# A change to a kernel

A Trainium2 kernel in raw Bass. Each change is traced through the code before it is run; then its result is given, and at the end why.

## The inputs

From the reference program:

~~~python
D_MODEL = 1024
BATCH = 1
SEQ = 256
DEPTH = 2
HEAD_DIM = 64
ROPE_DIM = HEAD_DIM // 4
ROPE_THETA = 500000.0
NORM_EPS = 1e-6
Q_BLOCK = 128
SCALE = HEAD_DIM ** -0.5
NEG = -1e30
FORCE = 1e9
NSA_HEADS = 5
CMP_BLOCK = 32
CMP_STRIDE = 16
CMP_HIDDEN = 128
SLC_BLOCK = 64
SLC_TOPN = 16
WIN = 512
DSA_HEADS = 5
IDX_HEADS = 8
IDX_DIM = 32
IDX_ROPE_DIM = IDX_DIM // 4
DSA_TOPK_MAX = 256
DIL_PAIRS = ((128, 1), (512, 4), (2048, 16))
DIL_HEADS_PER_GROUP = 2
DIL_HEADS = len(DIL_PAIRS) * DIL_HEADS_PER_GROUP
DIL_KEYS = DIL_PAIRS[0][0] // DIL_PAIRS[0][1] + 1
D_MIX = (NSA_HEADS + DSA_HEADS + DIL_HEADS) * HEAD_DIM
D_FF = 2816
CONV_WIDTH = 3
IN_SPLITS = (
    NSA_HEADS * HEAD_DIM,
    HEAD_DIM, HEAD_DIM,
    HEAD_DIM, HEAD_DIM,
    HEAD_DIM, HEAD_DIM,
    3 * NSA_HEADS,
    DSA_HEADS * HEAD_DIM, HEAD_DIM, HEAD_DIM,
    IDX_HEADS * IDX_DIM, IDX_DIM, IDX_HEADS,
    DIL_HEADS * HEAD_DIM, DIL_HEADS * HEAD_DIM, DIL_HEADS * HEAD_DIM,
)
DEPTH_2 = 1
def setup_inputs(seed=0):
    out = dict(first_inputs(seed))
    for name, value in second_inputs(seed + 1).items():
        if name != "x":
            out[name + "_2"] = value
    return out
def setup_inputs(seed=0):
    import zlib
    import numpy as np
    out = dict(_drawn_inputs(seed))
    spreads = {}
    factors = {'cmp_pos': 4.847,
     'conv_b': 3.905,
     'lru_b_a_2': 64.0,
     'lru_b_x_2': 52.181,
     'hgrn_norm_2': 3.982,
     'lru_conv_b_2': 4.097}
    for name, (base, spread) in spreads.items():
        noise = np.random.default_rng([zlib.crc32(name.encode()), seed]).standard_normal(out[name].shape)
        drawn = base * np.exp(spread * noise) if base else spread * noise
        out[name] = jnp.asarray(drawn.astype(out[name].dtype))
    for name, factor in factors.items():
        out[name] = (out[name] * factor).astype(out[name].dtype)
    return out
~~~

## The kernel

This version passes the check below. Parts that the changes do not touch are left out, as marked.

~~~python
from contextlib import ExitStack
import numpy as np
import concourse.bass as bass
from concourse import mybir
F32 = mybir.dt.float32
F32R = mybir.dt.float32r
BF16 = mybir.dt.bfloat16
ALU = mybir.AluOpType
ACT = mybir.ActivationFunctionType
AX = mybir.AxisListType
D = 1024
L = 256
FF = 2816
NFT = FF // 128
NEG = -1e30
# ... lines 16 to 19 left out
PCOLS = 2624
BRANCHES = (3, 1, 0, 2)
LEVELS = (1, 2, 4, 8, 16, 32, 64)
BLOCKS = [(0, 512), (512, 512), (1024, 512), (1536, 512), (2048, 512), (2560, 64)]
C_IQ, C_IK, C_IW, C_G, C_KC, C_VC, C_KB = 0, 256, 288, 296, 312, 376, 440
C_QA, C_KS, C_KW, C_QB, C_QC, C_KD = 512, 832, 896, 960, 1280, 1664
# ... lines 26 to 44 left out
class Line:
# ... lines 46 to 57 left out
    def now(self):
        return (self.sem, self.n)
# ... lines 60 to 85 left out
def program(nc, wst, prm, msk, prm2, gains, lvl, x, out, NLAYERS=2, SECOND=True):
    ctx = ExitStack()
    with ctx:
# ... lines 89 to 92 left out
        V, A, T, G = (Line(q, sem(n)) for q, n in ((nc.vector, "s_dve"), (nc.scalar, "s_act"),
                                                    (nc.tensor, "s_pe"), (nc.gpsimd, "s_pool")))
# ... lines 95 to 100 left out
        X = sb("X", [128, 2, D])
        XN = sb("XN", [128, 2, D])
        hh = sb("hh", [128, 8, L], F32R)
        hl = sb("hl", [128, 8, L], F32R)
        prmt = sb("prmt", [128, NPRM])
        mskt = sb("mskt", [128, 9, 128], BF16)
        PQ = sb("PQ", [128, 2 * PCOLS + 22 * L])
        P = PQ[:, 0:2 * PCOLS].rearrange("p (t c) -> p t c", t=2)
        QT = PQ[:, 2 * PCOLS:].rearrange("p (j q) -> p j q", q=L)
        gb = sb("gb", [128, D])
        rl = sb("rl", [128, 2, 512])
# ... lines 112 to 114 left out
        PB = [ctx.enter_context(nc.psum_tensor(f"pb{i}", [128, 512], F32)) for i in range(8)]
        free = [None] * 8
# ... lines 117 to 119 left out
        ident = prm_("ident")
# ... lines 121 to 124 left out
        def take(n):
            a = small["n"]
            small["n"] += n
            assert small["n"] <= 1152
            return sm[:, a:a + n]
# ... lines 130 to 139 left out
        hi_t, lo_t, used = {}, {}, {}
# ... lines 141 to 165 left out
        def want(*kind):
            m = st["use"]
            st["use"] += 1
            assert plan[m][:len(kind)] == kind, (plan[m], kind)
            while st["split"] < len(plan) and st["split"] <= m + AHEAD:
                if st["split"] >= RAW and st["split"] - RAW not in released:
                    break
                split()
            assert st["split"] > m
            return m
        def parts(m, **kw):
            return whi[:, m % SPL, :], wlo[:, m % SPL, :]
        def rows_by_tokens(m, banks, k0, nk, width, first, last, hT):
            wh, wl = (w[:, 0:nk * width].rearrange("p (k c) -> p k c", k=nk) for w in parts(m))
            ah, al = hT
            def go(e, t):
                for k in range(nk):
                    T.wait(h_ready[k0 + k])
                    s = slice(t * 128, t * 128 + 128)
                    o = PB[banks[t]][:, 0:width]
                    e.matmul(o, ah[:, k0 + k, s], wh[:, k, :], start=first and k == 0, stop=False)
                    e.matmul(o, ah[:, k0 + k, s], wl[:, k, :], start=False, stop=False)
                    mm = e.matmul(o, al[:, k0 + k, s], wh[:, k, :], start=False, stop=last and k == nk - 1)
                return mm
            done = [T(lambda e: go(e, t), hi_t[m], lo_t[m], free[banks[t]] if first else None) for t in range(2)]
            used[m] = done[1]
            return done
        def rows_by_features(m, bank, hT):
            wh, wl = (w.rearrange("p (k c) -> p k c", k=8) for w in parts(m))
            ah, al = hT
            def go(e, j):
                o = PB[bank][:, j * L:j * L + L]
                s = slice(j * 128, j * 128 + 128)
                for k in range(8):
                    T.wait(h_ready[k])
                    e.matmul(o, wh[:, k, s], ah[:, k, :], start=k == 0, stop=False)
                    e.matmul(o, wh[:, k, s], al[:, k, :], start=False, stop=False)
                    mm = e.matmul(o, wl[:, k, s], ah[:, k, :], start=False, stop=k == 7)
                return mm
            T(lambda e: go(e, 0), hi_t[m], lo_t[m], free[bank])
            used[m] = T(lambda e: go(e, 1))
            return used[m]
        h_ready = [None] * 8
        def turn(src, pairs, moving, ready, gain):
            tt = {}
            for t in range(2):
                for b, bank in pairs:
                    def go(e):
                        for i in range(2):
                            o = PB[bank][:, i * L + t * 128:i * L + t * 128 + 128]
                            s = src[:, t, (2 * b + i) * 128:(2 * b + i) * 128 + 128]
                            if moving is None:
                                mm = e.transpose(o, s, ident)
                            else:
                                mm = e.matmul(o, s, moving[:, t, :], start=True, stop=True)
                        return mm
                    tt[b] = T(go, t_prm, *ready[t], free[bank])
            for b, bank in pairs:
                if gain is None:
                    both = [(slice(2 * b, 2 * b + 2), PB[bank][:, :].rearrange("p (k q) -> p k q", k=2), 1.0)]
                else:
                    both = [(2 * b + i, PB[bank][:, i * L:i * L + L], gain[:, 2 * b + i:2 * b + i + 1]) for i in range(2)]
                for o, p, g in both:
                    a = A(lambda e: e.activation(hh[:, o, :], p, ACT.Copy, scale=g), tt[b])
                for o, p, g in both:
                    v = V(lambda e: e.scalar_tensor_tensor(hl[:, o, :], p, g, hh[:, o, :].bitcast(F32),
                                                           ALU.mult, ALU.subtract), a, tt[b])
                free[bank] = v
                h_ready[2 * b] = h_ready[2 * b + 1] = v
        for i in range(2):
            rows = slice(64 - 64 * i, 128 - 64 * i)
            V(lambda e: e.memset(QT[rows, 9 + 2 * i:11 + 2 * i, :], 0.0))
            t_zero = V(lambda e: e.memset(QT[rows, 13 + i, :], 0.0))
        half = take(8)
        t_half = V(lambda e: e.memset(half, -0.5))
        nscr = [take(8), take(8)]
        norms = {"n": 0}
        def rms(ready):
# ... lines 244 to 247 left out
            for t in range(2):
                for n in range(2):
                    a[t] = A(lambda e: e.activation(E[:, 2 * t + n, :], X[:, t, 512 * n:512 * n + 512], ACT.Square,
                                                    scale=1.0 / 32, accum_out=ss[:, 2 * t + n:2 * t + n + 1]),
                             ready[t, n])
            for t in range(2):
                v = V(lambda e: e.scalar_tensor_tensor(ms[:, t:t + 1], ss[:, 2 * t:2 * t + 1], 1e-6,
                                                       ss[:, 2 * t + 1:2 * t + 2], ALU.add, ALU.add), a[t])
                g.append(G(lambda e: e.tensor_tensor(r[:, t:t + 1], ms[:, t:t + 1], half[:, 0:1], ALU.pow), v, t_half))
            return r, g
        def add_rows(tts, bank_of):
            for t in range(2):
                for n in range(2):
                    b, xs = bank_of[t, n], X[:, t, 512 * n:512 * n + 512]
                    free[b] = t_X[t, n] = V(lambda e: e.tensor_tensor(xs, xs, PB[b][:, :], ALU.add), tts[t, n])
        for t in range(2):
            dma(s_xt[t], X[:, t, :], x[0, 128 * t:128 * t + 128, :])
# ... lines 265 to 268 left out
        def norm_turn(gain, *ready):
            r, g = rms(t_X)
            diag = PT[:, 0, 0:256].rearrange("p (t c) -> p t c", t=2)
            a = [A(lambda e: e.activation(diag[:, t, :], ident, ACT.Copy, scale=r[:, t:t + 1]), g[t], t_prm)
# ... lines 273 to 275 left out
            turn(X, [(b, b) for b in range(4)], diag, [(q, *ready) for q in a], gain)
        dma(s_gb, gb[:, :], gains[0])
        def layer(l):
            base = small["n"]
            norm_turn(prm_(f"n1{l}"))
            hT = (hh, hl)
            ev = {}
# ... lines 283 to 296 stand in the diff
                ev[b] = (a, v)
            rt = [take(128) for _ in range(4)]
            def rope(c0, nh, hd, r2, cos, sin, *waits):
                n = 2 * nh * r2
                view = P[:, :, c0:c0 + nh * hd].rearrange("p t (h d) -> p t h d", d=hd)
                x1, x2 = view[:, :, :, 0:r2], view[:, :, :, r2:2 * r2]
                tb = [q[:, 0:n].rearrange("p (t h r) -> p t h r", t=2, r=r2) for q in rt]
                def tab(c):
                    return c.rearrange("p (t r) -> p t r", t=2).unsqueeze(2).broadcast_to([128, 2, nh, r2])
                before = V.now()
                for o, xx, c in ((tb[0], x1, cos), (tb[1], x2, sin), (tb[2], x2, cos), (tb[3], x1, sin)):
                    V(lambda e, o=o, xx=xx, c=c: e.tensor_tensor(o, xx, tab(c), ALU.mult), before, t_prm, *waits)
                w = V.now()
                V(lambda e: e.tensor_tensor(x1, tb[0], tb[1], ALU.subtract), w)
                return V(lambda e: e.tensor_tensor(x2, tb[2], tb[3], ALU.add), w)
            bankq = [4]
            tr_ready = {}
            evs = [0]
            def transposed(tiles, *waits):
                for n in range(0, len(tiles), 2):
# ... lines 317 to 319 left out
                    def go(e):
                        for i, (c, w, _, _) in enumerate(pair):
                            for t in range(2):
                                mm = e.transpose(PB[b][0:w, i * L + t * 128:i * L + t * 128 + 128], P[:, t, c:c + w],
                                                 ident)
                        return mm
                    tt = T(go, t_prm, *waits, free[b])
                    evs[0] += 1
                    for i, (c, w, scale, copies) in enumerate(pair):
                        for slot, r0, r1, rows in copies:
                            src, dst = PB[b][r0:r0 + rows, i * L:i * L + L], QT[r1:r1 + rows, slot, :]
                            if evs[0] % 2:
                                q = A(lambda e: e.activation(dst, src, ACT.Copy, scale=scale), tt, zeroed.get(slot))
                            else:
                                q = V(lambda e: e.tensor_scalar(dst, src, scale, None, ALU.mult), tt, zeroed.get(slot))
                            tr_ready.setdefault(slot, []).append(q)
                    free[b] = q
            def full(slot, c, scale=1.0):
                return (c, 128, scale, [(slot, 0, 0, 128)])
            R, SW, KB, KD, CT = 0, 9, 13, 15, 21
            IQ, IK, KCV, U = 15, 17, 21, 6
            causal = mskt[:, 1, :]
            z = G(lambda e: e.memset(QT[:, IK:IK + 4, :], 0.0), T.now())
            zeroed = {**{i: z for i in range(IK, IK + 4)}, **{i: t_zero for i in range(SW, SW + 6)}}
            project(0)
            w = rope(C_IQ, 9, 32, 4, prm_("cosi"), prm_("sini"), *ev[0])
            w2 = rope(C_KB, 1, 64, 8, prm_("cosh"), prm_("sinh"), *ev[0])
            gs = take(32)[:, 0:30].rearrange("p (t g) -> p t g", t=2)
            a = A(lambda e: e.activation(gs, P[:, :, C_G:C_G + 15], ACT.Exp, scale=-1.0), *ev[0])
            v = V(lambda e: e.tensor_scalar(gs, gs, 1.0, None, ALU.add), a)
            t_gs = V(lambda e: e.reciprocal(gs, gs), v)
            z = V(lambda e: e.memset(E[:, 0:2, 0:272], 0.0), V.now(), T.now(), A.now())
            project(1)
            transposed([full(IQ, C_IQ), full(IQ + 1, C_IQ + 128),
                        (C_IK, 32, 1.0, [(IK + i, 0, 32 * i, 32) for i in range(4)]), full(KCV, C_KC),
                        (C_KB, 64, 1.0, [(KB, 0, 0, 64), (KB + 1, 0, 64, 64)])], w, w2, *ev[0])
            read_keys = tr_ready.pop(KCV)
            cp = []
            for c in range(2):
                s = QT[64 * c:64 * c + 64, KCV, :]
                cp.append(V(lambda e, c=c, s=s: e.tensor_copy(E[0:64, c, 0:L], s), z, *read_keys))
                cp.append(V(lambda e, c=c, s=s: e.tensor_copy(E[64:128, c, 0:L - 1], s[:, 1:L]), z, *read_keys))
            cpos = V.now()
            for c in range(2):
                o = PT[:, c, 0:256].rearrange("p (j n) -> p j n", j=16)
                for hf in range(2):
                    sap = E[:, c, 16 * hf:16 * hf + 256].rearrange("p (n j i) -> p i j n", n=16, j=8, i=2)[:, 0, :, :]
                    pos = prm_(f"pos{l}")[:, 16 * c + 8 * hf:16 * c + 8 * hf + 8].unsqueeze(2).broadcast_to([128, 8, 16])
                    t_pos = V(lambda e: e.tensor_tensor(o[:, 8 * hf:8 * hf + 8, :], sap, pos, ALU.add), cpos, t_prm)
            project(2)
            transposed([full(U + i, C_QA + 128 * i, 0.125) for i in range(3)], *ev[1])
            w = rope(C_QA, 8, 64, 8, prm_("cosh"), prm_("sinh"), T.now(), *ev[1])
            sc, selm = shared["sc"], shared["selm"]
            tsc = V.now()
            t_index = [q for i in range(IQ, IK + 4) for q in tr_ready.pop(i)]
            nr = 0
            for t in (1, 0):
                n = 128 * (t + 1)
                for h in range(4):
                    b = 4 + (nr % 2)
                    def go(e, t=t, h=h, b=b, n=n):
                        for i in range(2):
                            mm = e.matmul(PB[b][:, i * n:i * n + n], QT[:, IQ + i, 128 * t:128 * t + 128],
                                          QT[:, IK + h, 0:n], start=True, stop=True)
                        return mm
                    tt = T(go, *t_index, free[b])
                    a = A(lambda e, b=b, n=n, nr=nr: e.activation(rl[:, nr % 2, 0:2 * n], PB[b][:, 0:2 * n], ACT.Relu,
                                                                   scale=0.0625), tt, rlf.get(nr - 2))
                    free[b] = a
                    for i in range(2):
                        wc = P[:, t, C_IW + h + 4 * i:C_IW + h + 4 * i + 1]
                        if h + i == 0:
                            tsc = V(lambda e, t=t, nr=nr, n=n, wc=wc: e.tensor_scalar(
                                sc[:, t, 0:n], rl[:, nr % 2, 0:n], wc, None, ALU.mult), a, tsc, T.now(), *ev[0])
                        else:
                            tsc = V(lambda e, t=t, nr=nr, n=n, i=i, wc=wc: e.scalar_tensor_tensor(
                                sc[:, t, 0:n], rl[:, nr % 2, i * n:i * n + n], wc, sc[:, t, 0:n], ALU.mult, ALU.add), a, tsc)
                    rlf[nr] = tsc
                    nr += 1
                tsc = V(lambda e, t=t: e.tensor_tensor(sc[:, t, 128 * t:128 * t + 128], sc[:, t, 128 * t:128 * t + 128],
                                                       causal, ALU.add), tsc, t_msk)
            rlf.clear()
# ... lines 402 to 407 stand in the diff
                       w, *ev[1])
            w = rope(C_QB + 64, 8, 64, 8, prm_("cosh"), prm_("sinh"), *ev[2])
            for c in range(2):
                m = want("raw", l, "c", c)
                def go(e):
                    w = raw[:, m % RAW, :].rearrange("p (j h) -> p j h", j=16)
                    for j in range(16):
                        mm = e.matmul(PB[7][0:16, 128 * c:128 * c + 128], PT[:, c, 16 * j:16 * j + 16], w[:, j, :],
                                      start=j == 0, stop=j == 15)
                    return mm
                tt = T(go, hi_t[m], t_pos, free[7])
                released[m] = (tt,)
                load()
            hx = take(32)
            hidden = E[0:16, 3, 0:256]
            v = V(lambda e: e.tensor_copy(hidden, PB[7][0:16, 0:256]), tt, T.now(), V.now())
            def go(e):
                for c in range(2):
                    mm = e.transpose(PB[7][:, 16 * c:16 * c + 16], hidden[:, 128 * c:128 * c + 128], ident[0:16, 0:16])
                return mm
# ... lines 428 to 430 left out
            h2, h3 = take(32), take(32)
            v = V(lambda e: e.tensor_tensor(h2, hx, hx, ALU.mult), v0)
            v = V(lambda e: e.tensor_scalar(h2, h2, 0.044715, 1.0, ALU.mult, ALU.add), v)
            v = V(lambda e: e.tensor_tensor(h2, h2, hx, ALU.mult), v)
            a = A(lambda e: e.activation(h3, h2, ACT.Tanh, scale=float(np.sqrt(2.0 / np.pi))), v)
            v = V(lambda e: e.scalar_tensor_tensor(h3, h3, 1.0, hx, ALU.add, ALU.mult), a)
            h5 = take(80)
            V(lambda e: e.tensor_scalar(h5.rearrange("p (h n) -> p h n", h=5),
# ... lines 439 to 451 stand in the diff
                for hf in range(2):
                    e.matmul(PB[7][64 * hf:64 * hf + 64, 32:48], w2p[:, 0:64], h2[:, 0:16], start=True, stop=True)
                return e.matmul(PB[7][0:80, 64:128], h5, w2p[:, 64:128], start=True, stop=True)
            tt = T(go, t_gelu, t_prm, free[7])
            kcm = take(32)
            vbd = shared["vbd"]
            v1 = V(lambda e: e.memset(kcm, 0.0), T.now())
            for i in range(2):
                kr = slice(64 * i, 64 * i + 64)
                t_kcm = V(lambda e: e.tensor_copy(kcm[kr, 16 * i:16 * i + 16], PB[7][kr, 32:48]), tt, v1)
            t_vbd = V(lambda e: e.tensor_tensor(vbd[:, :, :], PB[7][0:80, 64:128].unsqueeze(1).broadcast_to([80, 5, 64]),
                                                prm_("blk")[0:80, :].rearrange("p (h d) -> p h d", h=5), ALU.mult), tt, t_prm)
            free[7] = t_vbd
            transposed([full(R + 4 + i, C_QB + 64 + 128 * i, 0.125) for i in range(2)], w, *ev[2])
            wq, w = w, rope(C_QC + 256, 8, 64, 8, prm_("cosh"), prm_("sinh"), *ev[3])
            def go(e):
                for t in range(2):
                    for j in range(3):
                        o = 96 * t + 32 * j
                        mm = e.matmul(PB[6][:, o:o + 32], QT[:, U + j, 128 * t:128 * t + 128], kcm, start=True, stop=True)
                return mm
            tt = T(go, t_kcm, *(q for i in range(U, U + 3) for q in tr_ready.pop(i)), free[6])
            ce = take(160)
            cev = ce.rearrange("p (t h n) -> p t h n", t=2, h=5)
            cm, cd = take(10), take(10)
            cmv = cm.rearrange("p (t h) -> p t h", t=2)
            cmk = prm_("cmask").rearrange("p (t n) -> p t n", t=2).unsqueeze(2)
            free[6] = v = V(lambda e: e.tensor_tensor(
# ... lines 480 to 525 stand in the diff
            def segment(k, h, t):
                if k in (SL, WI):
                    return 21 * t + 2 * h + (k == WI), R + h // 2, C_VW if k == WI else C_VS
                if k == DI:
                    return 21 * t + 10 + h, R + 6 + h // 2, C_VD + 64 * h
                return 21 * t + 16 + h, R + (7 + h) // 2, C_VB
            cuts = {("nsa", 0): [(0, 1), (2, 3), (4,)], ("nsa", 1): [(h,) for h in range(5)],
# ... lines 533 to 539 stand in the diff
            open_banks = set()
            def segments(j):
                k, t, hs, _ = jobs[j]
                return [(q, h) for h in hs for q in ((SL, WI) if k == "nsa" else (k,))]
            def scores(j):
                k, t, hs, _ = jobs[j]
                b, n = j % 2, 128 * (t + 1)
                segs = segments(j)
                ns = len(segs)
                def go(e):
                    if k == DS:
                        mask = selm[:, t, 0:n].unsqueeze(1).broadcast_to([128, ns, n])
                    elif k == "nsa":
                        mask = causalm[:, 256 - n:256].unsqueeze(1).broadcast_to([128, ns, n])
                    else:
                        mask = dilm[:, hs[0] // 2:hs[0] // 2 + ns, 256 - n:256]
                    e.matmul(PB[b][:, 0:ns * n].rearrange("p (h n) -> p h n", h=ns), identb, mask, start=True, stop=False)
                    for i, h in enumerate(hs):
                        if k == "nsa":
                            key, w = QT[:, SW + 2 * (h % 2):SW + 2 * (h % 2) + 2, 0:n], 2 * n
                            o = PB[b][:, i * w:i * w + w].rearrange("p (s n) -> p s n", s=2)
                        else:
                            key, w = QT[:, KD + h if k == DI else KB + (7 + h) % 2, 0:n], n
                            o = PB[b][:, i * w:i * w + w]
# ... lines 564 to 569 stand in the diff
                    v = V(lambda e: e.tensor_reduce(nm[:, c:c + 1], PB[b][:, 0:3 * n], AX.X, ALU.max, negate=True), tt)
                    j_exp[j] = free[b] = A(lambda e: e.activation(E[:, j % 4, 0:3 * n], PB[b][:, 0:3 * n], ACT.Exp,
                                                                  bias=nm[:, c:c + 1], accum_out=den[:, c:c + 1]),
                                           v, e_free.get(j - 4))
                    return
                at_ = [segment(q, h, t)[0] for q, h in segs]
                step = at_[1] - at_[0] if ns > 1 else 1
                c = nm[:, at_[0]:at_[-1] + 1:step]
                v = V(lambda e: e.tensor_reduce(c, PB[b][:, 0:ns * n].rearrange("p (h n) -> p h n", n=n),
                                                AX.X, ALU.max, negate=True), tt)
                for i, s in enumerate(at_):
                    a = A(lambda e: e.activation(E[:, j % 4, i * n:i * n + n], PB[b][:, i * n:i * n + n], ACT.Exp,
                                                 bias=nm[:, s:s + 1], accum_out=den[:, s:s + 1]), v, e_free.get(j - 4))
                j_exp[j] = free[b] = a
            def normed(j):
                k, t, hs, last = jobs[j]
                n = 128 * (t + 1)
                if k == DI and t == 0:
                    c = 10 + hs[0]
                    v = V(lambda e: e.reciprocal(co[:, c:c + 1], den[:, c:c + 1]), j_exp[j])
# ... lines 590 to 592 left out
                if k == DI:
                    if len(hs) == 2:
                        return
                    s = 31 + hs[0] % 2
                    nmv, dn = nm[:, s:s + 5:2], den[:, s:s + 5:2]
                    f, w3, mn, z = f6[:, 0:3], f6[:, 3:6], z4[:, 0:1], z4[:, 1:2]
                    v = V(lambda e: e.tensor_reduce(mn, nmv, AX.X, ALU.min), V.now(), j_exp[j])
                    a = A(lambda e: e.activation(f, nmv, ACT.Exp, scale=-1.0, bias=mn), v)
                    v = V(lambda e: e.tensor_tensor(w3, f, dn, ALU.mult), a)
                    v = V(lambda e: e.tensor_reduce(z, w3, AX.X, ALU.add), v)
                    v = V(lambda e: e.reciprocal(z, z), v)
# ... lines 604 to 607 left out
                at_ = [segment(q, h, t)[0] for q, h in segments(j)]
                cv = co[:, at_[0]:at_[-1] + 1]
                v = V(lambda e: e.reciprocal(cv, den[:, at_[0]:at_[-1] + 1]), j_exp[j])
                if k == "nsa":
                    gv = g0[:, t, hs[0]:hs[-1] + 1, 1:3]
                    cw_ = cv.rearrange("p (h b) -> p h b", b=2)
                    v = V(lambda e: e.tensor_tensor(cw_, cw_, gv, ALU.mult), v, t_gs)
# ... lines 615 to 617 left out
            def turned(j):
                t = jobs[j][1]
                b, n = 2 + j % 2, len(segments(j)) * (t + 1) * 128
                def go(e):
                    for c in range(0, n, 128):
                        mm = e.transpose(PB[b][:, c:c + 128], E[:, j % 4, c:c + 128], ident)
                    return mm
                tt = T(go, j_norm[j], free[b])
                e_free[j] = tt
                o, p = PT[:, j % 2, 0:n], PB[b][:, 0:n]
                j_pt[j] = free[b] = A(lambda e: e.activation(o, p, ACT.Copy), tt, pt_free.get(j - 2))
            def values(j):
                k, t, hs, _ = jobs[j]
                segs = segments(j)
                def go(e):
                    for h in hs:
                        f = h if k == "nsa" else (5 + h if k == DI else 11 + h)
                        o = PB[4 + f // 4][64 * (f % 2):64 * (f % 2) + 64,
                                           L * (f // 2 % 2) + 128 * t:L * (f // 2 % 2) + 128 * t + 128]
                        ops = [(P[:, kt, segment(q, g, t)[2]:segment(q, g, t)[2] + 64],
                                PT[:, j % 2, 128 * (i * (t + 1) + kt):128 * (i * (t + 1) + kt) + 128])
                               for i, (q, g) in enumerate(segs) if g == h for kt in range(t + 1)]
                        if k == "nsa":
                            ops.append((vbd[:, h, :], QT[0:80, CT, 128 * t:128 * t + 128]))
# ... lines 642 to 648 stand in the diff
            def mixed(b, tt):
                p = PB[4 + b][:, :].rearrange("p (k q) -> p k q", k=2)
                o = slice(2 * b, 2 * b + 2)
                a = A(lambda e: e.activation(hh[:, o, :], p, ACT.Copy), tt)
                v = V(lambda e: e.tensor_tensor(hl[:, o, :], p, hh[:, o, :].bitcast(F32), ALU.subtract), a, tt)
                free[4 + b] = h_ready[2 * b] = h_ready[2 * b + 1] = v
            OUTB = {(0, 0): 4, (1, 0): 5, (0, 1): 0, (1, 1): 1}
            tts = {}
# ... lines 657 to 673 stand in the diff
                    t_val = values(i - 4)
                if i == dil_end + 4:
                    mixed(0, t_val)
                    mixed(1, t_val)
# ... lines 678 to 683 stand in the diff
            out_rows(1, 1)
            add_rows(tts, OUTB)
            norm_turn(prm_(f"n2{l}"))
            cw, cbp = prm_(f"cw{l}"), prm_(f"cb{l}")
            gh, gl = shared["gh"], shared["gl"]
            g_ready, g_free = {}, {}
            def down(j):
                m = want("d", l, "down", j)
                wh, wl = (w.rearrange("p (k c) -> p k c", k=2) for w in parts(m))
                def go(e, t):
                    s = slice(128 * t, 128 * t + 128)
                    for k in range(2):
                        ah, al = gh[:, j % 2, k, s], gl[:, j % 2, k, s]
                        for n in range(2):
                            o = PB[4 + 2 * t + n][:, :]
                            c = slice(512 * n, 512 * n + 512)
                            ends = dict(stop=j == 10 and k == 1)
                            e.matmul(o, ah, wh[:, k, c], start=j == 0 and k == 0, stop=False)
                            e.matmul(o, ah, wl[:, k, c], start=False, stop=False)
                            mm = e.matmul(o, al, wh[:, k, c], start=False, **ends)
                    return mm
                ts = [T(lambda e: go(e, t), hi_t[m], lo_t[m], *g_ready[j], *(free[4:8] if j == 0 else ())) for t in range(2)]
                used[m] = g_free[j] = ts[1]
                return ts
            cc_free = None
            for j in range(11):
                ba, bu = (0, 1) if j % 2 == 0 else (2, 3)
                ta = rows_by_features(want("f", l, "up", j), ba, hT)
                tu = rows_by_features(want("f", l, "up", 11 + j), bu, hT)
# ... lines 713 to 732 left out
                a = A(lambda e: e.activation(gh[:, j % 2, :, :], th[:, :, :], ACT.Copy), v, g_free.get(j - 2))
                v = V(lambda e: e.tensor_tensor(gl[:, j % 2, :, :], th[:, :, :], gh[:, j % 2, :, :].bitcast(F32),
                                                ALU.subtract), a, g_free.get(j - 2))
# ... lines 736 to 742 left out
        def second_block():
            hT = (hh, hl)
            at2, n2 = second_layout()
            gone = (V.now(), A.now(), T.now())
# ... lines 747 to 764 left out
            for t in range(2):
                for n in range(2):
                    c = slice(512 * n, 512 * n + 512)
# ... lines 768 to 777 left out
            def keep_y(n, src, *waits):
                a = A(lambda e: e.activation(gh[:, n % 2, :, :], src, ACT.Copy), *waits, y_used.get(n - 2))
                y_tok[n] = V(lambda e: e.tensor_tensor(gl[:, n % 2, :, :], src, gh[:, n % 2, :, :].bitcast(F32),
                                                       ALU.subtract), a, *waits)
# ... lines 782 to 819 left out
                        def go(e):
                            for t in range(2):
                                s = slice(128 * t, 128 * t + 128)
                                mm = e.matmul(PB[b][:, 256 * t:256 * t + 256].rearrange("p (h q) -> p h q", h=2),
                                              left[:, f, s], Z[i % 2][:, :, f, s], start=True, stop=True)
                            return mm
# ... lines 826 to 890 left out
                def go(e, t):
                    for h in range(4):
                        hf, f = h % 2, h // 2
                        o = PB[4 + t][:, 64 * h:64 * h + 64]
                        vs = slice(64 * h, 64 * h + 64)
                        if t:
                            e.matmul(o, sc2v[:, f, hf, :], vt[:, 0, vs], start=True, stop=False)
                        mm = e.matmul(o, SCv[:, f, t, hf, :], vt[:, t, vs], start=not t, stop=True)
                    return mm
# ... lines 900 to 918 left out
                def go(e):
                    for f in range(2):
                        for t in range(2):
                            mm = e.transpose(PB[6][:, 256 * f + 128 * t:256 * f + 128 * t + 128],
                                             yo[:, t, 128 * f:128 * f + 128], ident)
                    return mm
# ... lines 925 to 977 left out
                    def go(e):
                        for f in range(2):
                            mm = e.matmul(PB[6 + i][:, 256 * f:256 * f + 256], wm[:, f, :], xc[:, f, :], start=True, stop=True)
                        return mm
# ... lines 982 to 1041 left out
                def go(e):
                    for f in range(2):
                        mm = e.matmul(PB[6][:, 256 * f:256 * f + 256], pw[:, f, :], s2[:, f, :], start=True, stop=True)
                    return mm
# ... lines 1046 to 1105 left out
            for n, k in enumerate(BRANCHES):
# ... lines 1107 to 1122 left out
                wh, wl = (w.rearrange("p (k c) -> p k c", k=2) for w in parts(m))
                for e2 in range(4):
                    b = 2 + e2 % 2
                    def go(e):
                        for i in range(2):
                            s = slice(128 * (2 * e2 + i), 128 * (2 * e2 + i) + 128)
                            o = PB[b][:, 256 * i:256 * i + 256]
                            for kk in range(2):
                                e.matmul(o, wh[:, kk, s], gh[:, n % 2, kk, :], start=kk == 0, stop=False)
                                e.matmul(o, wh[:, kk, s], gl[:, n % 2, kk, :], start=False, stop=False)
                                mm = e.matmul(o, wl[:, kk, s], gh[:, n % 2, kk, :], start=False, stop=kk == 1)
                        return mm
# ... lines 1135 to 1179 left out
            tts, banks = {}, {(t, n): 4 + 2 * t + n for t in range(2) for n in range(2)}
# ... lines 1181 to 1189 left out
            def down(j):
                m = want("d", 2, "down", j)
                wh, wl = (w.rearrange("p (k c) -> p k c", k=2) for w in parts(m))
                def go(e, t):
                    s = slice(128 * t, 128 * t + 128)
                    for k in range(2):
                        ah, al = gh[:, j % 2, k, s], gl[:, j % 2, k, s]
                        for n in range(2):
                            o = PB[4 + 2 * t + n][:, :]
                            c = slice(512 * n, 512 * n + 512)
                            e.matmul(o, ah, wh[:, k, c], start=j == 0 and k == 0, stop=False)
                            e.matmul(o, ah, wl[:, k, c], start=False, stop=False)
                            mm = e.matmul(o, al, wh[:, k, c], start=False, stop=j == 15 and k == 1)
                    return mm
# ... lines 1204 to 1222 left out
        shared = {"sc": sb("sc", [128, 2, L]), "selm": sb("selm", [128, 2, L], BF16), "vbd": sb("vbd", [80, 5, 64]),
                  "gh": sb("gh", [128, 2, 2, L], F32R), "gl": sb("gl", [128, 2, 2, L], F32R),
                 "cc": sb("cc", [128, 2, L]), "th": sb("th", [128, 2, L])}
# ... lines 1226 to 1272 left out
    for m, (_, l, name, j, k, w) in enumerate(plan):
# ... lines 1274 to 1289 left out
def lay_params(inputs):
# ... lines 1291 to 1311 left out
    cm = np.where((ends[None, :] <= q[:, None]) & (np.arange(16) < 15)[None, :], 0.0, NEG)
# ... lines 1313 to 1373 left out
~~~

## The check

Each version is built for the chip and then run in the instruction-level simulator with its race detector on. The run must end, and the outputs must be finite and agree with the reference within bounds. A version can fail by a data race, a semaphore race, a deadlock, NaN or inf, wrong values, a read of memory that it has not written, or a refusal by the build. The simulator fills memory that was never written with NaN and refuses most reads of bytes that still belong to an earlier tile.

## Change 1, to the kernel above

~~~diff
--- before.py
+++ after.py
@@ -283,14 +283,10 @@
             def project(b):
                 c0, w = BLOCKS[b]
                 banks = (0, 1) if b % 2 == 0 else (2, 3)
-                if b < 5:
-                    m = want("t", l, "in", b, 0)
-                    rows_by_tokens(m, banks, 0, 4, w, True, False, hT)
-                    m = want("t", l, "in", b, 1)
-                    tt = rows_by_tokens(m, banks, 4, 4, w, False, True, hT)
-                else:
-                    m = want("t", l, "in", b, 0)
-                    tt = rows_by_tokens(m, banks, 0, 8, w, True, True, hT)
+                m = want("t", l, "in", b, 0)
+                rows_by_tokens(m, banks, 0, 4, w, True, False, hT)
+                m = want("t", l, "in", b, 1)
+                tt = rows_by_tokens(m, banks, 4, 4, w, False, True, hT)
                 a = A(lambda e: e.activation(P[:, 0, c0:c0 + w], PB[banks[0]][:, 0:w], ACT.Copy), tt[0])
                 v = V(lambda e: e.tensor_copy(P[:, 1, c0:c0 + w], PB[banks[1]][:, 0:w]), tt[1])
                 free[banks[0]], free[banks[1]] = a, v
@@ -402,6 +398,31 @@
             for i, rows in ((0, slice(64, 128)), (1, slice(0, 64))):
                 z = V(lambda e: e.memset(QT[rows, KD + i:KD + 6:2, :], 0.0), T.now())
                 zeroed.update({KD + j: z for j in range(i, 6, 2)})
+            m8 = take(8)
+            def topk(t, rounds, v):
+                n = 128 * (t + 1)
+                for _ in range(rounds):
+                    v = V(lambda e: e.max(m8, sc[:, t, 0:n]), v)
+                    v = V(lambda e: e.match_replace(sc[:, t, 0:n], m8, sc[:, t, 0:n], -3e38), v)
+                return v
+            t_sel = []
+            def selection():
+                v = tsc
+                for t in (1, 0):
+                    for _ in range(8):
+                        v = topk(t, 1, v)
+                        yield
+                for t in range(2):
+                    n = 128 * (t + 1)
+                    q = V(lambda e, t=t, n=n: e.tensor_scalar(sc[:, t, 0:n], sc[:, t, 0:n], -2e38, NEG, ALU.is_gt, ALU.mult), v)
+                    dg = slice(128 * t, 128 * t + 128)
+                    if t:
+                        V(lambda e: e.tensor_copy(selm[:, 1, 0:128], sc[:, 1, 0:128]), q, T.now())
+                    t_sel.append(V(lambda e, t=t, dg=dg: e.tensor_tensor(selm[:, t, dg], sc[:, t, dg], causal, ALU.min),
+                                   q, T.now()))
+            selecting = selection()
+            for _ in range(6):
+                next(selecting)
             project(3)
             transposed([full(R + i, C_QA + 128 * i, 0.125) for i in range(4)]
                        + [(C_KS, 128, 1.0, [(SW + 2 * j + i, 64 * i, 64 * j, 64) for i in range(2) for j in range(2)])],
@@ -439,13 +460,6 @@
                                         h3[:, 16:32].unsqueeze(1).broadcast_to([128, 5, 16]), 0.5, None, ALU.mult), v)
             v = V(lambda e: e.tensor_scalar(h2[:, 0:16], h3[:, 0:16], 0.5, None, ALU.mult), v)
             t_gelu = v
-            m8 = take(8)
-            def topk(t, rounds, v):
-                n = 128 * (t + 1)
-                for _ in range(rounds):
-                    v = V(lambda e: e.max(m8, sc[:, t, 0:n]), v)
-                    v = V(lambda e: e.match_replace(sc[:, t, 0:n], m8, sc[:, t, 0:n], -3e38), v)
-                return v
             project(4)
             w2p = prm_(f"cw2{l}")
             def go(e):
@@ -480,46 +494,23 @@
                 cev, PB[6][:, 0:192].rearrange("p (t h n) -> p t h n", t=2, h=6)[:, :, 0:5, :],
                 cmk.broadcast_to([128, 2, 5, 16]), ALU.add), tt, t_prm)
             transposed([full(R + 6, C_QC, 0.125), full(R + 7, C_QC + 128, 0.125)], wq, *ev[2])
-            v = V(lambda e: e.tensor_reduce(cmv, cev, AX.X, ALU.max), v)
-            v = V(lambda e: e.tensor_scalar(cm, cm, -1e29, None, ALU.max), v)
-            v = V(lambda e: e.tensor_tensor(cev, cev, cmv.unsqueeze(3).broadcast_to([128, 2, 5, 16]), ALU.subtract), v)
-            a = A(lambda e: e.activation(ce, ce, ACT.Exp), v)
-            v = V(lambda e: e.tensor_reduce(cd.rearrange("p (t h) -> p t h", t=2), cev, AX.X, ALU.add), a)
-            v = V(lambda e: e.tensor_scalar(cd, cd, 1e-30, None, ALU.max), v)
-            v = V(lambda e: e.reciprocal(cd, cd), v)
             g0 = gs.rearrange("p t (h b) -> p t h b", b=3)
-            v = V(lambda e: e.tensor_tensor(cd.rearrange("p (t h) -> p t h", t=2), cd.rearrange("p (t h) -> p t h", t=2),
-                                            g0[:, :, :, 0], ALU.mult), v, t_gs)
-            t_ce = V(lambda e: e.tensor_tensor(cev, cev, cd.rearrange("p (t h) -> p t h", t=2).unsqueeze(3)
-                                               .broadcast_to([128, 2, 5, 16]), ALU.mult), v)
-            project(5)
-            transposed([full(R + 8, C_QC + 256, 0.125)]
-                       + [(C_KD + 128 * g, 128, 1.0, [(KD + 2 * g + i, 64 * i, 64 * i, 64) for i in range(2)])
-                          for g in range(3)], w, *ev[3])
-            def go(e):
-                for t in range(2):
-                    mm = e.transpose(PB[7][0:80, 128 * t:128 * t + 128], ce[:, 80 * t:80 * t + 80], ident)
-                return mm
-            tt = T(go, t_ce, free[7])
-            t_ct = free[7] = A(lambda e: e.activation(QT[0:80, CT, :], PB[7][0:80, 0:256], ACT.Copy), tt)
-            t_sel = []
-            def selection():
-                v = tsc
-                for t in (1, 0):
-                    for _ in range(8):
-                        v = topk(t, 1, v)
-                        yield
-                for t in range(2):
-                    n = 128 * (t + 1)
-                    q = V(lambda e, t=t, n=n: e.tensor_scalar(sc[:, t, 0:n], sc[:, t, 0:n], -2e38, NEG, ALU.is_gt, ALU.mult), v)
-                    dg = slice(128 * t, 128 * t + 128)
-                    if t:
-                        V(lambda e: e.tensor_copy(selm[:, 1, 0:128], sc[:, 1, 0:128]), q, T.now())
-                    t_sel.append(V(lambda e, t=t, dg=dg: e.tensor_tensor(selm[:, t, dg], sc[:, t, dg], causal, ALU.min),
-                                   q, T.now()))
-            selecting = selection()
-            for _ in range(4):
-                next(selecting)
+            cmp_ready = [v]
+            def compressed_softmax():
+                v = cmp_ready[0]
+                v = V(lambda e: e.tensor_reduce(cmv, cev, AX.X, ALU.max), v)
+                v = V(lambda e: e.tensor_scalar(cm, cm, -1e29, None, ALU.max), v)
+                v = V(lambda e: e.tensor_tensor(cev, cev, cmv.unsqueeze(3).broadcast_to([128, 2, 5, 16]), ALU.subtract), v)
+                a = A(lambda e: e.activation(ce, ce, ACT.Exp), v)
+                yield
+                v = V(lambda e: e.tensor_reduce(cd.rearrange("p (t h) -> p t h", t=2), cev, AX.X, ALU.add), a)
+                v = V(lambda e: e.tensor_scalar(cd, cd, 1e-30, None, ALU.max), v)
+                v = V(lambda e: e.reciprocal(cd, cd), v)
+                v = V(lambda e: e.tensor_tensor(cd.rearrange("p (t h) -> p t h", t=2), cd.rearrange("p (t h) -> p t h", t=2),
+                                                g0[:, :, :, 0], ALU.mult), v, t_gs)
+                cmp_ready[0] = V(lambda e: e.tensor_tensor(cev, cev, cd.rearrange("p (t h) -> p t h", t=2).unsqueeze(3)
+                                                   .broadcast_to([128, 2, 5, 16]), ALU.mult), v)
+                yield
             den, nm, co = take(42), take(42), take(42)
             f6, z4 = take(6), take(4)
             SL, WI, DI, DS = "slc", "win", "dil", "dsa"
@@ -533,7 +524,6 @@
                     (DI, 0): [(0, 2, 4), (1, 3, 5)], (DI, 1): [(0, 2), (4,), (1, 3), (5,)],
                     (DS, 0): [(0, 1, 2), (3, 4)], (DS, 1): [(0, 1), (2, 3), (4,)]}
             jobs = [(k, t, hs, hs is cuts[k, t][-1]) for k in ("nsa", DI, DS) for t in (0, 1) for hs in cuts[k, t]]
-            qready = [q for i in tr_ready for q in tr_ready[i]] + [t_zero, *zeroed.values()]
             j_exp, j_pt, j_norm, s_free = {}, {}, {}, {}
             e_free, pt_free = {}, {}
             nj = len(jobs)
@@ -564,6 +554,9 @@
                         mm = e.matmul(o, QT[:, segment(segs[0][0] if k == "nsa" else k, h, t)[1], 128 * t:128 * t + 128],
                                       key, start=False, stop=i == len(hs) - 1)
                     return mm
+                kept = range(SW, SW + 4) if k == "nsa" else [KB, KB + 1] if k == DS else [KD + h for h in hs]
+                slots = [segment(q, h, t)[1] for q, h in segs] + list(kept)
+                qready = [q for i in slots for q in (*tr_ready[i], zeroed.get(i))]
                 tt = T(go, *qready, free[b], t_msk, *(t_sel if k == DS else ()))
                 if k == DI and t == 0:
                     c = 10 + hs[0]
@@ -642,7 +635,7 @@
                         for i, (vv, pp) in enumerate(ops):
                             mm = e.matmul(o, vv, pp, start=i == 0, stop=i == len(ops) - 1)
                     return mm
-                pt_free[j] = T(lambda e: go(e), j_pt[j], *ev[4], *ev[5], t_ct, t_vbd,
+                pt_free[j] = T(lambda e: go(e), j_pt[j], *ev[4], *(ev[5] if k == DI else ()), cmp_ready[0], t_vbd,
                                 *(free[4 + q] for q in range(4) if q not in open_banks))
                 open_banks.update(range(4))
                 return pt_free[j]
@@ -657,17 +650,63 @@
             def out_rows(k, n):
                 m = want("t", l, "out", n, k)
                 tts[0, n], tts[1, n] = rows_by_tokens(m, (OUTB[0, n], OUTB[1, n]), 4 * k, 4, 512, k == 0, k == 1, hT)
+            at_once = [i for i in range(nj) if jobs[i][0:2] == (DI, 1)]
+            def last_values():
+                m = want("t", l, "in", 5, 0)
+                wh, wl = (w[:, 0:512].rearrange("p (k c) -> p k c", k=8) for w in parts(m))
+                o, turned_ = PB[7][0:64, 0:256], PB[7][:, 256:384]
+                def go(e):
+                    for k in range(8):
+                        e.matmul(o, wh[:, k, :], hh[:, k, :], start=k == 0, stop=False)
+                        e.matmul(o, wh[:, k, :], hl[:, k, :], start=False, stop=False)
+                        mm = e.matmul(o, wl[:, k, :], hh[:, k, :], start=False, stop=k == 7)
+                    return mm
+                used[m] = tt = T(go, hi_t[m], lo_t[m], free[7])
+                a = A(lambda e: e.activation(rl[0:64, 0, 0:256], o, ACT.Copy), tt, V.now())
+                yield
+                def go(e):
+                    for t in range(2):
+                        mm = e.transpose(turned_[:, 64 * t:64 * t + 64], rl[0:64, 0, 128 * t:128 * t + 128],
+                                         ident[0:64, 0:64])
+                    return mm
+                tt = T(go, a)
+                c0, w = BLOCKS[5]
+                v = V(lambda e: e.tensor_copy(P[:, :, c0:c0 + w], turned_.rearrange("p (t c) -> p t c", t=2)), tt)
+                free[7] = v
+                ev[5] = (v,)
+                yield
+            def dilated_keys():
+                transposed([full(R + 8, C_QC + 256, 0.125)]
+                           + [(C_KD + 128 * g, 128, 1.0, [(KD + 2 * g + i, 64 * i, 64 * i, 64) for i in range(2)])
+                              for g in range(3)], w, *ev[3])
+            def compressed_weights():
+                def go(e):
+                    for t in range(2):
+                        mm = e.transpose(PB[6][0:80, 128 * t:128 * t + 128], ce[:, 80 * t:80 * t + 80], ident)
+                    return mm
+                tt = T(go, cmp_ready[0], free[6])
+                cmp_ready[0] = free[6] = A(lambda e: e.activation(QT[0:80, CT, :], PB[6][0:80, 0:256], ACT.Copy), tt)
+            softmax = compressed_softmax()
             dil_end = max(i for i in range(nj) if jobs[i][0] == DI)
             for i in range(nj + 4):
+                if 3 <= i < nj + 3:
+                    turned(i - 3)
                 if i < nj:
                     if jobs[i][0] == DS:
                         for _ in selecting:
                             pass
                     scores(i)
-                if 1 <= i < nj + 1:
+                    if i == 1:
+                        rest = last_values()
+                        next(rest)
+                    if i == 3:
+                        next(rest)
+                        compressed_weights()
+                        dilated_keys()
+                if 1 <= i < nj + 1 and i - 1 not in at_once:
                     normed(i - 1)
-                if 3 <= i < nj + 3:
-                    turned(i - 3)
+                if i in at_once:
+                    normed(i)
                 if i == nj + 3:
                     out_rows(0, 1)
                 if i >= 4:
@@ -678,6 +717,7 @@
                 if i == nj + 1:
                     out_rows(0, 0)
                 next(selecting, None)
+                next(softmax, None)
             mixed(2, t_val)
             mixed(3, t_val)
             out_rows(1, 0)
~~~

### Trace

1. Hunks in order.
 - `project`: the `b < 5` branch goes; only blocks 0 to 4 remain.
 - `m8`, `topk` and `selection` move before `project(3)`, with six steps run there instead of four later. They touch `sc`, `selm`, `m8`.
 - The compressed softmax becomes a generator over `ce`, `cm`, `cd`; `project(5)`, its transposes and the `ce` transpose leave that place.
 - The global `qready` becomes one built per job from slots.
 - `values` waits `ev[5]` only for DI, and `cmp_ready[0]` in place of `t_ct`.
 - New: `last_values` (PB[7], `rl`, P columns 2560 to 2623), `dilated_keys` (QT slot 8 and slots 15 to 20), `compressed_weights` (PB[6], slot CT).
 - Job loop: `turned` runs first, `normed` runs at once for DI with t = 1, and `softmax` advances each trip.

2. Job numbering from `cuts`: nsa t=0 is 0..2, nsa t=1 is 3..7, DI t=0 is 8, 9, DI t=1 is 10..13, DS is 14..18. So `nj` = 19, `at_once` = 10..13, `dil_end` = 13.

3. Selection. Does it end before DS reads `selm`? There are 16 yields. Six are taken early, trips 0..9 take ten more, and trip 10 runs the tail that fills `t_sel`. Job 14 is the first DS job and also drains `selecting`. The start `v = tsc` is the last `sc` write, already issued. Each `topk` op waits on the one before it. The writes to `selm` carry `T.now()`, later than any old matmul read. `m8` is only moved, so the `small` total is unchanged.

4. Order of weights. `want` asserts the plan kind. Between `project(4)` and `want("t", l, "in", 5, 0)` at trip 1 no other `want` is issued; the next is `out_rows(0, 0)` at trip 20. The sequence is what it was, and `used[m]` is set inside `last_values` before the next `want`.

5. `last_values`, first half (trip 1). The weight is `w[:, 0:512]` as 8 × 64, the same 512 elements that 8 × 64 token rows used. Stationary is [128, 64], moving is `hh[:, k, :]` [128, 256], output is `PB[7][0:64, 0:256]`, 1 KiB of one bank. There is no `h_ready` wait. Are `hh` and `hl` ready? `project(0)` on the same queue already ran `T.wait(h_ready[k0 + k])` for k 0..7. They are first overwritten by `mixed` at trip 17 or later, which waits `t_val`, a later TensorE instruction; the Trainium skill's TensorE page says matmuls complete in program order. The bank waits `free[7]`, which is `t_vbd`, the last reader.
 `rl[0:64, 0, 0:256]` was last read by the VectorE index scores; the ScalarE write waits `tt, V.now()`, which covers them.

6. `last_values`, second half (trip 3). Both transposes wait `a`, so ScalarE has left PB[7]. They write columns 256 to 383 on all partitions; clearing written-bits there hurts nothing, since the first group is complete and read. Shapes: input [64, 128], identity [64, 64], output [128, 64]. The VectorE copy waits on both and writes P as [128, 2, 64]: tokens by features, the layout `project(5)` gave. In the next layer, `rl` is written with `rlf` empty; that write waits a later TensorE token, so these transposes have ended. The name `w` is local there, while `parts(m)` is unpacked by a generator expression with its own `w`. `dilated_keys` sees the layer's `w`, the last `rope` result.

7. Does dropping `ev[5]` for nsa expose an early read? The column constant line for the V columns is left out. However, `values(0)` at trip 4 waits `free[4..7]`, because `open_banks` is empty, and `free[7]` is exactly the VectorE copy `v`. All later TensorE work follows that wait, so block 5 is ordered whichever columns it holds.

8. Softmax generator. Trip 0 runs to the Exp on `ce`, and trip 1 finishes, setting `cmp_ready[0]`. `compressed_weights` at trip 3 waits it and `free[6]`, the VectorE mask add that read PB[6]. It then sets both `cmp_ready[0]` and `free[6]` to the ScalarE copy into `QT[0:80, CT, :]`. `values(0)` at trip 4 waits it. Slot CT is slot KCV; its old VectorE readers precede the softmax ops on the same queue, and the chain runs through `cmp_ready`. The vector inputs and `t_gs` keep their waits.

9. `dilated_keys` at trip 3. The bank choice in `transposed` is left out, but `free[b]` is waited and updated, and `values(0)` waits `free[4..7]` at trip 4. It writes slot 8, which was U + 2: the compressed score matmuls reading it are earlier TensorE work than `tt`. Slots 15 to 20 wait `zeroed` and come after the index matmuls. Its waits `w, *ev[3]` are retained, and its first user, job 8, is issued at trip 8.

10. Per-job `qready`. Missing key or unguarded slot?
 - nsa: queries 0..2, keys 9..12. Slots 0..3 and 9..12 were filled after `project(3)`; `zeroed` gives `t_zero`.
 - DI: queries 6..8 and KD + h, with 6 and 7 from the C_QC transposes, and 8 and KD from step 9. `zeroed` gives the memset of the other half.
 - DS: queries 3..5, keys 13 and 14. Slot 3 is from C_QA, 4 and 5 from C_QB, 13 and 14 from C_KB.
 Popped entries U, IQ and IK are refilled before lookup, and KCV, popped too, is in no job's slots, so no KeyError arises. A None from `zeroed.get` has the form already passed elsewhere, for example `free[b]` at first use.
 E[:, 3] held `hidden`; its transposes precede job 3's scores on TensorE, whose token the exponential's VectorE predecessor waits.

11. Loop reordering. `turned(i-3)` at the start of trip i needs `j_norm[i-3]`. Normal jobs are normed at trip i-2. DI job 10 returns early and gets its token from `normed(11)` at trip 11 (by lines partly left out, as before); `turned(10)` is trip 13. Jobs 12 and 13: `normed(13)` at trip 13, `turned(12)` at trip 15. At trip 10 `normed(9)` and `normed(10)` both run; trips 11 to 14 skip the delayed one, so none runs twice. E slot: `scores(i)` waits `e_free[i-4]`, set by `turned(i-4)` in trip i-1. PT: `turned(j)` at trip j+3 waits `pt_free[j-2]`, set at trip j+2. Banks 0 and 1 are freed by `project(4)`, 2 and 3 by `project(3)`.

12. Cycles. Each printed wait takes a token of an instruction issued earlier in the one program order, so queue order plus waits has no cycle; `split` and `load` keep their sequence.

13. No fault is found. The riskiest new access is the VectorE write of P block 5 through PB[7], read by `values`; `free[7] = v` together with `*(free[4 + q] ...)` closes it, ahead of `ev[5]` for DI. What remains uncertain is in left-out lines. A pass is the forecast.

Verdict before the run: it passes the check (chance of passing: 85 in 100).

### Result

The version passed the check.

## Why change 1 passed

A near version failed with a data race:

~~~text
PsumBankConflict: PSUM bank conflict (core 0): Activation READ(pb7) and the earlier PE WRITE(pb7) both use PSUM bank 7, partitions 0-31, and nothing orders them: the earlier instruction is PE instruction #389 and engine Activation is only synchronized with PE instructions through #379.
Prior Instruction I-975 :  PE Matmult out=[dt.float32@pb7_set+384:[[512, 128], [1, 128]]] in=[dt.float32@prmt_set+928:[[1056, 128], [1, 128]], dt.float32@PQ_set+4544:[[10880, 128], [1, 128]]] start_tensor_calc=True stop_tensor_calc=True is_transpose=True tile_size=(128, 128) tile_position=(0, 0)  update:S[s_pe]++1
[cut]
~~~

From that version to this one:

~~~diff
--- before.py
+++ after.py
@@ -697,13 +697,11 @@
                             pass
                     scores(i)
-                    if i == 2:
-                        dilated_keys()
                     if i == 1:
                         rest = last_values()
                         next(rest)
                     if i == 3:
+                        next(rest)
                         compressed_weights()
-                    if i == 3:
-                        next(rest)
+                        dilated_keys()
                 if 1 <= i < nj + 1 and i - 1 not in at_once:
                     normed(i - 1)
~~~

The riskiest point is bank 7 between the two halves of `last_values`. The first half ends with ScalarE reading `PB[7][0:64, 0:256]` into `rl`, but `free[7]` is not updated until `free[7] = v` in the second half. A transpose into bank 7 issued in between would wait only a stale token.

The near version did that: it ran `dilated_keys()` at `i == 2`. The message's write is a transpose of `P` at 4544 = 2624 + 1664 + 256, the tile `C_KD + 128 * 2` for t = 1, at bank column 384. ScalarE was synchronized through PE #379, likely the last matmul of the first half: the two matmuls of `scores(2)` and eight transposes then give #389. The reader is cut from the message; likely it is the `rl` copy, because a copy of the transposes themselves waits their `tt`.

This version runs `next(rest)` before `dilated_keys()`. The second half's transposes wait `a`, the VectorE copy waits them, and `free[7] = v`. The wait on `free[b]` in `transposed` then orders the new writes after every old read. The message states the rule, that two engines on one bank and partitions need an order. The Trainium skill's PSUM page agrees: disjoint columns still collide, and the bank must be guarded.

On a chip. No chip run of this version is shown, and a pass in the simulator leaves that open.

The trace in hindsight. The forecast was right. Step 6 holds the useful order, "Both transposes wait `a`", but no step compares `dilated_keys` with the gap before `free[7] = v`; step 9 says only that "`free[b]` is waited and updated".

Step 7 is false: "`free[7]` is exactly the VectorE copy `v`". `dilated_keys` follows at the same trip and, by the bank in the near message, replaces it with its own copy's token. The order holds because its transposes waited `v` first. Step 13 repeats this: "`free[7] = v` together with `*(free[4 + q] ...)` closes it".

Steps 5, 8 and 9 rested on the left-out bank choice; step 8 does so in naming `free[6]` as the mask add, since a `transposed` call follows that add. The pass settles the doubts over left-out lines in the simulator only.

To carry over. When a bank is used in two steps with other work issued between them, check whether its free token is updated before any other user of that bank is issued. If it is updated only in the second step, everything that takes the bank on that token alone must come after that step.
